# A change to a kernel

A Trainium2 kernel in Tile for eight cores. Each change is traced through the code before it is run; then its result is given, and at the end why.

## The inputs

From the reference program:

~~~python
D_MODEL = 1024
BATCH = 1
SEQ = 1024
DEPTH = 1
A_HEADS = 8
A_HEAD_DIM = 64
A_QK = A_HEADS * 2 * A_HEAD_DIM
A_V = A_HEADS * 2 * A_HEAD_DIM
Q_BLOCK = 128
M_HEADS = 4
M_INNER = D_MODEL
M_HEAD_DIM = M_INNER // M_HEADS
CONV_WIDTH = 4
CHUNK = 64
NUM_BUCKETS = 32
MAX_DISTANCE = 128
D_FF = 4 * D_MODEL
N_IN = 2 * A_QK + A_V + 4 * M_INNER + 2 * M_HEADS + 2 * D_MODEL
EPS = 1e-6
kernel_name = "hybrid_diffattn_mlstm_gated_block"
_drawn_inputs = setup_float32
def setup_float32(seed: int = 0) -> dict:
    key = jax.random.key(0)
    ks = jax.random.split(key, 24)
    nrm = lambda k, shape, sc: jax.random.normal(k, shape, jnp.float32) * sc
    gain = lambda k, shape: 1.0 + 0.02 * jax.random.normal(k, shape, jnp.float32)
    return {
        "x": nrm(ks[0], (BATCH, SEQ, D_MODEL), 1.0),
        "c": nrm(ks[1], (BATCH, D_MODEL), 1.0),
        "w_ada": nrm(ks[2], (DEPTH, D_MODEL, 6 * D_MODEL), 0.5 * D_MODEL ** -0.5),
        "b_ada": nrm(ks[3], (DEPTH, 6 * D_MODEL), 0.02),
        "norm_mix_g": gain(ks[4], (DEPTH, D_MODEL)),
        "norm_ffn_g": gain(ks[5], (DEPTH, D_MODEL)),
        "w_in": nrm(ks[6], (DEPTH, D_MODEL, N_IN), D_MODEL ** -0.5),
        "b_igate": nrm(ks[7], (DEPTH, M_HEADS), 0.1),
        "b_fgate": jnp.linspace(3.0, 6.0, M_HEADS, dtype=jnp.float32)[None, :] + nrm(ks[8], (DEPTH, M_HEADS), 0.1),
        "qn_g": gain(ks[9], (DEPTH, A_HEAD_DIM)),
        "kn_g": gain(ks[10], (DEPTH, A_HEAD_DIM)),
        "lam_qk": nrm(ks[11], (DEPTH, 4, A_HEAD_DIM), 0.1),
        "subln_g": gain(ks[12], (DEPTH, 2 * A_HEAD_DIM)),
        "rel_table": nrm(ks[13], (NUM_BUCKETS, A_HEADS), 0.5),
        "conv_w": nrm(ks[14], (DEPTH, CONV_WIDTH, 2 * M_INNER), CONV_WIDTH ** -0.5),
        "conv_b": nrm(ks[15], (DEPTH, 2 * M_INNER), 0.02),
        "mhn_g": gain(ks[16], (DEPTH, M_HEAD_DIM)),
        "w_a": nrm(ks[17], (DEPTH, A_V, D_MODEL), A_V ** -0.5),
        "w_m": nrm(ks[18], (DEPTH, M_INNER, D_MODEL), M_INNER ** -0.5),
        "w_out": nrm(ks[19], (DEPTH, D_MODEL, D_MODEL), D_MODEL ** -0.5),
        "w_ff1": nrm(ks[20], (DEPTH, D_MODEL, D_FF), D_MODEL ** -0.5),
        "w_ff2": nrm(ks[21], (DEPTH, D_FF, D_MODEL), D_FF ** -0.5),
    }
def setup_float32(seed=0):
    import zlib
    import numpy as np
    out = dict(_drawn_inputs(seed))
    spreads = {}
    factors = {'norm_mix_g': 8.0,
     'norm_ffn_g': 6.206,
     'b_igate': 64.0,
     'qn_g': 8.0,
     'kn_g': 8.0,
     'lam_qk': 6.873,
     'subln_g': 32.024,
     'rel_table': 2.852,
     'conv_b': 64.0,
     'mhn_g': 34.288}
    for name, (base, spread) in spreads.items():
        noise = np.random.default_rng([zlib.crc32(name.encode()), seed]).standard_normal(out[name].shape)
        drawn = base * np.exp(spread * noise) if base else spread * noise
        out[name] = __import__('jax').numpy.asarray(drawn.astype(out[name].dtype))
    for name, factor in factors.items():
        out[name] = (out[name] * factor).astype(out[name].dtype)
    return out
def setup_inputs():
    return {k: jnp.asarray(v).astype(jnp.bfloat16) for k, v in setup_float32(0).items()}
~~~

## The kernel

This version passes the check below. Parts that the changes do not touch are left out, as marked.

~~~python
import math
import numpy as np
import concourse.bass as bass
from concourse import mybir
F32 = mybir.dt.float32
F16 = mybir.dt.float16
BF = mybir.dt.bfloat16
AF = mybir.ActivationFunctionType
OP = mybir.AluOpType
AX = mybir.AxisListType
GROUPS = [list(range(8))]
P = 128
EPS = 1e-6
MASKV = -60000.0
def input_shard_spec():
    return {"rel_table": (None, ("core_a", "core_b", "hbm"))}
PAIRS = [[0, 1], [2, 3], [4, 5], [6, 7]]
def _bucket(d):
    if d < 16:
        return d
    v = 16 + int(np.float32(np.log(np.float32(d) / np.float32(16))) / np.float32(math.log(8.0)) * np.float32(16))
    return min(v, 31)
# ... lines 23 to 49 left out
def kernel(tc, ins, outs):
# ... lines 51 to 56 left out
    scr = nc.dram_tensor("bias_scr", [512], F16)
    ex_in = nc.dram_tensor("ex_in", [P, 2048], BF)
    ex_out = nc.dram_tensor("ex_out", [2 * P, 2048], BF)
    pid = nc.sync.partition_id()
    head = pid // 2
    K = 1024
    es = contextlib.ExitStack()
    with es:
        es.enter_context(nc.allow_low_precision(reason="fp16 intermediates"))
        es.enter_context(nc.allow_non_contiguous_dma(reason="column slices"))
        cst = es.enter_context(tc.tile_pool(name="cst", bufs=1))
        bigA = es.enter_context(tc.tile_pool(name="bigA", bufs=1))
        bigB = es.enter_context(tc.tile_pool(name="bigB", bufs=1))
        pers = es.enter_context(tc.tile_pool(name="pers", bufs=1))
        wt = es.enter_context(tc.tile_pool(name="wt", bufs=1))
        mid = es.enter_context(tc.tile_pool(name="mid", bufs=1))
        rot = es.enter_context(tc.tile_pool(name="rot", bufs=2))
        ps = es.enter_context(tc.psum_pool(name="ps", bufs=2))
        def pa(dtype=F32):
            return ps.tile([P, 512 if dtype == F32 else 1024], dtype, tag="a", bufs=2, name="pa")
        def pb(dtype=F32):
            return ps.tile([P, 512 if dtype == F32 else 1024], dtype, tag="b", bufs=2, name="pb")
        def pw():
            return ps.tile([P, 1024], F32, tag="w", bufs=2, name="pw")
        def r2(dtype=F16, name="r2"):
            return rot.tile([P, 1024], dtype, tag="r2", bufs=8, name=name)
        def r4(name="r4"):
            return rot.tile([P, 1024], F32, tag="r4", bufs=2, name=name)
        def after(later, earlier, sync):
            kind = mybir.DependencyClass.Sync if sync else mybir.DependencyClass.NoSync
            tc.add_manual_dep(later.ins, earlier.ins.name, mybir.DependencyInfo(kind, mybir.DependencyReason.DATA), reason="placed by hand")
        LNX, EXT = "natural_log_exp_and_others", "exp_and_others"
        phase = [nc.scalar.preload_act_table_set(LNX)]
        in_phase = []
        def act(*a, **k):
            i = nc.scalar.activation(*a, **k)
            after(i, phase[-1], False)
            in_phase.append(i)
            return i
        def next_phase(name):
            p_ = nc.scalar.preload_act_table_set(name)
            for i in in_phase:
                after(p_, i, False)
            in_phase.clear()
            phase.append(p_)
        mhalf = cst.tile([P, 4], F32, name="mhalf")
        nc.gpsimd.memset(mhalf[:], -0.5)
        epsc = cst.tile([P, 2], F32, name="epsc")
        nc.vector.memset(epsc[:, 0:1], EPS)
        nc.vector.memset(epsc[:, 1:2], 1.0)
        def rstd(o, i, scale, bias=None):
            ln = act(o, i, AF.Ln, bias=epsc[:, 0:1] if bias is None else bias, scale=scale)
            nc.scalar.activation(o, o, AF.Exp, scale=-0.5)
            return ln
        bulk = []
        def paced(o, i, first=None):
            d = nc.sync.dma_start(o, i)
            if len(bulk) >= 3:
                after(d, bulk[-3], True)
            if first is not None:
                after(d, first, True)
            bulk.append(d)
            return d
        c16 = cst.tile([P, 4, P], F16, name="c16")
        R0 = cst.tile([16, P], BF, name="R0")
        Rb = cst.tile([2, P], BF, name="Rb")
        tab = cst.tile([32, 1], BF, name="tab")
        oh = bigA.tile([32, 512], F16, name="oh", offset=60 * K)
        mrow = bigA.tile([1, 512], F32, name="mrow", offset=61 * K)
# ... lines 126 to 129 left out
        xt = [bigA.tile([P, 1024], BF, name=f"x{i}", offset=12288 + i * 2048) for i in range(8)]
        def load_x(i):
            nc.sync.dma_start(xt[i][:], x[0, i * P:(i + 1) * P, :])
        load_x(0)
        wadA = bigA.tile([P, 8, 256], BF, name="wadA", offset=0)
# ... lines 135 to 144 left out
        R = cst.tile([32, P], BF, name="R")
        dup = lambda nm: bass.AP(tensor=ins[nm][0, :].tensor, offset=ins[nm][0, :].offset, ap=[[64, 1], [0, 2], [1, 64]])
        bif = cst.tile([P, 2], BF, name="bif")
        lqb = cst.tile([P, 4, 64], BF, name="lqb")
        c32 = cst.tile([P, 4, P], F32, name="c32")
        win = {}
        woff = 16 * K
        def load_win(nm, base, step=None):
            nonlocal woff
            t = bigB.tile([P, 8, P], BF, name=f"win_{nm}", offset=woff)
            woff += 2048
            nc.sync.dma_start(t[:], w_in[0, :, bass.ds(base + pid * P, P)].rearrange("(k p) n -> p k n", p=P))
            win[nm] = t
        NT = 384
        wtk = bigB.tile([P, 8, NT], BF, name="wtk", offset=16 * K + 6 * 2048)
        wgt = cst.tile([P, 8, 2], BF, name="wgt")
        load_win("mq", 3072)
        for qk in range(2):
# ... lines 163 to 183 left out
        xo = bigA.tile([P, 1024], BF, name="xo", offset=40 * K)
        nc.sync.dma_start(xo[:], x[0, bass.ds(pid * P, P), :])
        wadB = bigA.tile([P, 8, 512], BF, name="wadB", offset=4096)
        bulk.append(nc.sync.dma_start(wadB[:], w_ada[0, :, bass.ds(pid * 512 + 2048, 512)].rearrange("(k p) n -> p k n", p=P)))
        nac = bigA.tile([P, P], F32, name="nac", offset=57408)
        nc.gpsimd.memset(nac[:], 0.0)
        crep = bigA.tile([1, P], F32, name="crep", offset=30 * K)
        nc.gpsimd.memset(crep[:], 0.0)
        idb = cst.tile([P, P], BF, name="idb")
        oneb = cst.tile([P, P], BF, name="oneb")
# ... lines 194 to 197 left out
        p0 = cst.tile([P, 16], F32, name="p0")
        nc.vector.tensor_copy(p0[:], pc[:, 0:16])
        cT, gmix = p0[:, 0:8], p0[:, 8:16]
        cth = cst.tile([P, 8], F32, name="cth")
# ... lines 202 to 204 left out
        cond = cst.tile([P, 8], F16, name="cond")
# ... lines 206 to 211 left out
        mmA = cst.tile([P, 2], F32, name="mmA")
        nc.vector.tensor_copy(mmA[:], pm[:, 0:2])
        modA = cst.tile([P, 8, 2], F32, name="modA")
        with tc.collective(replica_groups=GROUPS, shared_outs=[modA[:]], sems=1) as cc:
# ... lines 216 to 219 left out
        Ga = cst.tile([P, 8], F32, name="Ga")
# ... lines 221 to 223 left out
        frow = bigA.tile([1, 512], F16, name="frow", offset=63 * K)
        nc.vector.tensor_tensor(frow[:], pF[0:1, :], mrow[:], OP.add)
        nc.sync.dma_start(scr[:].unsqueeze(0), frow[:])
        Hk = cst.tile([P, 2, P], F16, name="Hk")
        nc.sync.dma_start(Hk[:], bass.AP(tensor=scr[:].tensor, offset=0, ap=[[1, P], [P, 2], [1, P]]))
        ssx = cst.tile([P, 8], F32, name="ssx")
        rsx = cst.tile([P, 8], F32, name="rsx")
        dgx = []
        later = []
        hT = bigB.tile([P, 8, 1024], F16, name="hT", offset=0)
        for i in range(8):
# ... lines 235 to 240 left out
            t = bigA.tile([P, P], F16, name=f"dgx{i}", offset=28672 + i * 256)
# ... lines 242 to 244 left out
        def transposed(hf, fs, pts):
            for i in range(4):
                for f, pt_ in zip(fs, pts):
                    xmm[0] = nc.tensor.matmul(pt_[:, i * P:(i + 1) * P], lhsT=xt[hf * 4 + i][:, f * P:(f + 1) * P], rhs=dgx[hf * 4 + i][:], start=True, stop=True)
                    if pmm[0] is not None:
                        after(xmm[0], pmm[0], False)
            for f, pt_ in zip(fs, pts):
                o = hT[:, f, hf * 512:(hf + 1) * 512]
                if f % 2 == 0:
                    ev = nc.vector.tensor_scalar(o, pt_, Ga[:, f:f + 1], sh_a[:, f:f + 1], OP.mult, OP.add)
                    if hf == 0:
                        for d in [sq7] + later[4:]:
                            after(d, ev, False)
                else:
                    ev = nc.scalar.activation(o, pt_, AF.Identity, bias=sh_a[:, f:f + 1], scale=Ga[:, f:f + 1])
                    if hf == 0:
                        after(ln7, ev, False)
                    else:
                        in_phase.append(ev)
        def two(t):
            return [t[:, 0:512], t[:, 512:1024]]
        transposed(0, range(8), [pa()[:], pb()[:], pa()[:], pb()[:]] + two(pw()) + two(pw()))
        w3 = {}
        def load_w3(nm, first=None):
            t = wt.tile([P, 8, 1024], BF, name=nm, offset={"w_a": 0, "w_m": 16 * K, "w_out": 32 * K}[nm])
            src = ins[nm][0].rearrange("(k p) n -> p k n", p=P)
            for q in range(4):
                paced(t[:, 2 * q:2 * q + 2], src[:, 2 * q:2 * q + 2], first)
            w3[nm] = t
        load_w3("w_a")
        wf1 = [None] * 8
        def load_wf1(ks, first=None):
            for k in ks:
                if k < 4:
                    t = bigA.tile([P, 4096], BF, name=f"wf1_{k}", offset=k * 8192)
                else:
                    t = bigB.tile([P, 4096], BF, name=f"wf1_{k}", offset=(k - 4) * 8192)
                for q in range(2):
                    paced(t[:, q * 2048:(q + 1) * 2048], ins["w_ff1"][0, k * P:(k + 1) * P, q * 2048:(q + 1) * 2048], first)
                wf1[k] = t
        wf2 = [None] * 8
        def load_wf2(ks, first=None):
            for k in ks:
                if k < 4:
                    t = bigA.tile([P, 4, 1024], BF, name=f"wf2_{k}", offset=32 * K + k * 8192)
                else:
                    t = wt.tile([P, 4, 1024], BF, name=f"wf2_{k}", offset=(k - 4) * 8192)
                for q in range(2):
                    paced(t[:, 2 * q:2 * q + 2], ins["w_ff2"][0, k * 512 + q * 256:k * 512 + (q + 1) * 256, :].rearrange("(a p) n -> p a n", p=P), first)
                wf2[k] = t
        def proj_half(pt_, nm, hf):
            for k in range(8):
                pmm[0] = nc.tensor.matmul(pt_, lhsT=win[nm][:, k], rhs=hT[:, k, hf * 512:(hf + 1) * 512], start=(k == 0), stop=(k == 7))
        us, dgs = [], []
        mqk = bigA.tile([P, 2, 1024], BF, name="mqk", offset=0)
        for qk in range(2):
            u = bigA.tile([P, 1056], BF, name="u", offset=16 * K + qk * 2112)
            nc.vector.memset(u[:, 0:3], 0.0)
            us.append(u)
        def proj_m(qk, hf):
            pp = pb()
            proj_half(pp[:], ("mq", "mk")[qk], hf)
            nc.vector.tensor_copy(us[qk][:, 3 + hf * 512:515 + hf * 512], pp[:])
        def conv(qk, hf):
            sl = slice(hf * 512, (hf + 1) * 512)
            pv = pb()
            for j in range(4):
                nc.tensor.matmul(pv[:], lhsT=dgs[qk][:, j], rhs=us[qk][:, hf * 512 + j:hf * 512 + j + 512], start=(j == 0), stop=(j == 3))
            e = r4("e")
            act(e[:, 0:512], pv[:], AF.Tanh, bias=hcb[:, qk:qk + 1], scale=0.5)
            nc.vector.tensor_scalar(e[:, 512:1024], e[:, 0:512], 1.0, None, OP.add)
            nc.vector.scalar_tensor_tensor(mqk[:, qk, sl], pv[:], cbias[:, qk:qk + 1], e[:, 512:1024], OP.add, OP.mult)
        proj_m(0, 0)
        pR = pb(BF)
        after(nc.tensor.transpose(pR[:, 0:26], R[0:26, :], idb[0:26, 0:26]), pmm[0], False)
        par = cst.tile([P, 26], F32, name="par")
        nc.vector.tensor_copy(par[:], pR[:, 0:26])
        gffn, badB = par[:, 0:8], par[:, 8:12]
        cbias = par[:, 20:22]
        mhn, subln = par[:, 22:23], par[:, 23:24]
        gq = cst.tile([P, 1], F32, name="gq")
        nc.vector.tensor_scalar(gq[:], par[:, 24:25], 0.125, None, OP.mult)
        gk = par[:, 25:26]
        hcb = cst.tile([P, 2], F32, name="hcb")
        nc.vector.tensor_scalar(hcb[:], cbias, 0.5, None, OP.mult)
        blkb = cst.tile([P, P], BF, name="blkb")
        nc.vector.tensor_copy(blkb[:], BLK16)
        I32, TRI, ONE32, MSK = c32[:, 0], c32[:, 1], c32[:, 2], c32[:, 3]
        sel = cst.tile([P, 8], BF, name="sel")
        nc.vector.tensor_tensor(sel[:], I16[:, 0:8], I16[:, 64:72], OP.add)
        nc.vector.tensor_tensor(sel[:], sel[:], I16[:, 96:104], OP.add)
        lamp = cst.tile([P, 2], F32, name="lamp")
        lj = r2(BF, "lj")[:, 0:64]
        for t in range(2):
            nc.vector.scalar_tensor_tensor(lj, lqb[:, 2 * t], 1.0, lqb[:, 2 * t + 1], OP.mult, OP.mult, accum_out=lamp[:, t:t + 1])
        lame = cst.tile([P, 2], F32, name="lame")
        nc.scalar.activation(lame[:], lamp[:], AF.Exp)
        nlam = cst.tile([P, 1], F32, name="nlam")
        nc.vector.scalar_tensor_tensor(nlam[:], lame[:, 1:2], -0.2, lame[:, 0:1], OP.add, OP.subtract)
        for qk in range(2):
            dg = bigA.tile([P, 4, P], BF, name="dg", offset=20608 + qk * K)
            for j in range(4):
                nc.vector.tensor_scalar(dg[:, j], I16, par[:, 12 + qk * 4 + j:13 + qk * 4 + j], None, OP.mult)
            dgs.append(dg)
        qT = pers.tile([P, 1024], F16, name="qT", offset=0)
        kT = pers.tile([P, 1024], F16, name="kT", offset=2 * K)
        def proj_a(qk, hf):
            pp = (pw if hf else pb)()
            proj_half(pp[:, 0:512], ("aq", "ak")[qk], hf)
            sq = r2(BF, "sq")
            nc.scalar.activation(sq[:, 0:512], pp[:, 0:512], AF.Square)
            p2 = pa()
            nc.tensor.matmul(p2[:], lhsT=blkb[:], rhs=sq[:, 0:512], start=True, stop=True)
            rr = r4("rr")[:, 0:512]
            rstd(rr, p2[:], 1.0 / 64)
            nc.vector.scalar_tensor_tensor((kT if qk else qT)[:, hf * 512:(hf + 1) * 512], pp[:, 0:512], (gk if qk else gq[:]), rr, OP.mult, OP.mult)
        va = pers.tile([P, 8, P], F16, name="va", offset=4 * K)
        vm = pers.tile([P, 8, P + 2], BF, name="vm", offset=6 * K)
        nc.vector.memset(vm[:, :, P:P + 2], 1.0)
        smo = pers.tile([P, 8, P], F16, name="smo", offset=8256)
        def token_major(i):
            b1 = pb()
            for k in range(8):
                nc.tensor.matmul(b1[:, 0:NT], lhsT=hT[:, k, i * P:(i + 1) * P], rhs=wtk[:, k, :], start=(k == 0), stop=(k == 7))
            nc.vector.tensor_copy(va[:, i], b1[:, 0:128])
            nc.scalar.activation(vm[:, i, 0:128], b1[:, 128:256], AF.Copy)
            nc.vector.tensor_copy(smo[:, i], b1[:, 256:384])
        ysT = pers.tile([P, 8, P], F16, name="ysT", offset=14400)
        yraw = bigA.tile([P, 8, P], F32, name="yraw", offset=58368)
        yss = mid.tile([P, 8], F32, name="yss")
        def att_scores(qb):
            W = (qb + 1) * P
            pr_, pss_ = [], []
            lsum = rot.tile([P, 4], F32, tag="lsum", bufs=3, name="lsum")
            nm_ = rot.tile([P, 2], F32, tag="nm", bufs=3, name="nm")
# ... lines 380 to 400 left out
        def att_values(qb, lsum, pr_):
            nc.vector.reciprocal(lsum[:, 2:4], lsum[:, 0:2])
            d1 = rot.tile([P, P], F16, tag="dgt", bufs=6, name="d1")
            d2 = rot.tile([P, P], F16, tag="dgt", bufs=6, name="d2")
# ... lines 405 to 407 left out
            for k0 in range(0, qb + 1, 4):
                k1 = min(k0 + 4, qb + 1)
                pt = pa()
                for kb in range(k0, k1):
                    o = pt[:, (kb - k0) * P:(kb - k0 + 1) * P]
                    nc.tensor.matmul(o, lhsT=pr_[0][:, kb * P:(kb + 1) * P], rhs=d1[:], start=True, stop=False)
                    nc.tensor.matmul(o, lhsT=pr_[1][:, kb * P:(kb + 1) * P], rhs=d2[:], start=False, stop=True)
                if k0 == 0:
                    nc.scalar.activation(pT[:, 0:k1 * P], pt[:, 0:k1 * P], AF.Copy)
                else:
                    nc.vector.tensor_copy(pT[:, k0 * P:k1 * P], pt[:, 0:(k1 - k0) * P])
            po = pa()
            for kb in range(qb + 1):
                lastv[0] = nc.tensor.matmul(po[:, 0:P], lhsT=pT[:, kb * P:(kb + 1) * P], rhs=va[:, kb], start=(kb == 0), stop=(kb == qb))
            oj = rot.tile([P, P], BF, tag="hj", name="oj")
            nc.scalar.activation(oj[:], po[:, 0:P], AF.Square, scale=128.0 ** -0.5, accum_out=yss[:, qb:qb + 1])
            nc.vector.tensor_copy(yraw[:, qb], po[:, 0:P])
        att = {}
        def S(qb):
            att[qb] = att_scores(qb)
        def V(qb):
            att_values(qb, *att[qb])
        sg = [pers.tile([P, 8, P], F16, name=f"sg{t}", offset=10304 + t * 2 * K) for t in range(2)]
        def merge_gate(t, hf):
            pp = pw()[:, 0:512]
            proj_half(pp, ("ga", "gm")[t], hf)
            act(sg[t][:, hf * 4:hf * 4 + 4].rearrange("p a b -> p (a b)"), pp, AF.Tanh, scale=0.5)
        transposed(1, range(4), [pa()[:], pa()[:]] + two(pw()))
        proj_m(1, 0)
        transposed(1, range(4, 8), [pa()[:], pa()[:]] + two(pw()))
        proj_a(0, 0)
        proj_m(0, 1)
        proj_a(1, 0)
        proj_m(1, 1)
        gps = pa()
        gts = gps[:, 0:16].rearrange("p (i g) -> p i g", g=2)
        for i in range(8):
            for k in range(8):
                g_ = nc.tensor.matmul(gps[:, 2 * i:2 * i + 2], lhsT=hT[:, k, i * P:(i + 1) * P], rhs=wgt[:, k, :], start=(k == 0), stop=(k == 7))
                after(g_, pmm[0], False)
        proj_a(0, 1)
        fi = mid.tile([P, 8], F32, name="fi")
        zf = mid.tile([P, 8], F32, name="zf")
        nc.vector.tensor_scalar(fi[:], gts[:, :, 0], bif[:, 0:1], None, OP.add)
        nc.vector.tensor_scalar(zf[:], gts[:, :, 1], bif[:, 1:2], None, OP.add)
        az = mid.tile([P, 8], F32, name="az")
        nc.vector.scalar_tensor_tensor(az[:], zf[:], -1.0, zf[:], OP.mult, OP.max)
        ez = mid.tile([P, 8], F32, name="ez")
        nc.scalar.activation(ez[:], az[:], AF.Exp, scale=-1.0)
        lz = mid.tile([P, 8], F32, name="lz")
        act(lz[:], ez[:], AF.Ln, bias=epsc[:, 1:2])
        lf = mid.tile([P, 8], F32, name="lf")
        nc.vector.scalar_tensor_tensor(lf[:], zf[:], 0.0, lz[:], OP.min, OP.subtract)
        pfx = mid.tile([P, 9], F32, name="pfx")
        nc.vector.memset(pfx[:, 0:1], 0.0)
        zz = mid.tile([P, 8], F32, name="zz")
        nc.vector.memset(zz[:], 0.0)
        nc.vector.tensor_tensor_scan(pfx[:, 1:9], lf[:], zz[:], 0.0, OP.add, OP.add)
        pFc = pa()
        nc.tensor.matmul(pFc[:, 0:8], lhsT=TRI, rhs=lf[:], start=True, stop=False)
        nc.tensor.matmul(pFc[:, 0:8], lhsT=ONE32, rhs=pfx[:, 0:8], start=False, stop=True)
        Fc = mid.tile([P, 8], F32, name="Fc")
        nc.vector.tensor_copy(Fc[:], pFc[:, 0:8])
        ac = mid.tile([P, 8], F32, name="ac")
        nc.vector.tensor_tensor(ac[:], fi[:], Fc[:], OP.subtract)
        for g0 in (0, 64, 96):
            nc.vector.tensor_scalar(nac[:, g0:g0 + 8], ac[:], -1.0, None, OP.mult)
        proj_a(1, 1)
        pq = pa()
        nc.tensor.transpose(pq[:, 0:P], nac[:], I32)
        m8 = mid.tile([P, P], F32, name="m8")
        nc.vector.tensor_tensor_scan(m8[:], pq[:, 0:P], zz[:, 0:1].to_broadcast([P, P]), 0.0, OP.min, OP.min)
        pq2 = pa()
        nc.tensor.transpose(pq2[0:1, 0:8], m8[0:8, P - 1:P], I32[0:8, 0:8])
        crow = mid.tile([1, 9], F32, name="crow")
        nc.vector.memset(crow[:, 0:1], 0.0)
        nc.vector.tensor_tensor_scan(crow[:, 1:9], pq2[0:1, 0:8], zz[0:1, :], 0.0, OP.min, OP.min)
        for g0 in (0, 64, 96):
            nc.vector.tensor_copy(crep[:, g0:g0 + 8], crow[:, 0:8])
        next_phase(EXT)
        conv(0, 0)
        token_major(0)
        conv(0, 1)
        S(0)
        conv(1, 0)
        token_major(1)
        conv(1, 1)
        nc.gpsimd.dma_start(ex_in[:, :], mqk[:].rearrange("p a b -> p (a b)"))
        custom_comms.collective(tc, "AllGather", OP.bypass, PAIRS, [ex_in[:, :]], [ex_out[:, :]])
        mF = bigA.tile([P, 2, 2, 1024], BF, name="mF", offset=32 * K)
        mFd = nc.gpsimd.dma_start(mF[:].rearrange("p d a b -> p d (a b)"), ex_out[:, :].rearrange("(d p) n -> p d n", p=P))
        load_w3("w_m", mFd)
        load_w3("w_out")
        S(1)
        token_major(2)
        pq3 = pa()
        nc.tensor.matmul(pq3[:, 0:1], lhsT=crep[:], rhs=ONE32[0:1, 0:1], start=True, stop=True)
        nc.tensor.matmul(pq3[:, 16:25], lhsT=ONE32[0:1, :], rhs=crow[:], start=True, stop=True)
        ncr = mid.tile([P, 10], F32, name="ncr")
        nc.vector.tensor_copy(ncr[:, 0:1], pq3[:, 0:1])
        nc.vector.tensor_copy(ncr[:, 1:10], pq3[:, 16:25])
        nc.vector.tensor_scalar(m8[:], m8[:], ncr[:, 0:1], None, OP.min)
        mp = bigA.tile([P, P], BF, name="mp", offset=57920)
        md = bigA.tile([P, P], F32, name="md", offset=64576)
        nc.vector.tensor_copy(mp[:], m8[:])
        nc.vector.tensor_tensor(md[64:P], m8[64:P], mp[64:P], OP.subtract)
        nc.vector.tensor_copy(mp[64:P], md[64:P])
        nc.vector.tensor_tensor(mp[96:P], md[96:P], mp[96:P], OP.subtract)
        pm = pb()
        for j in range(4):
            for k in range(8):
                nc.tensor.matmul(pm[:, j:j + 1], lhsT=wadB[:, k, j * P:(j + 1) * P], rhs=cond[:, k:k + 1], start=(k == 0), stop=(k == 7))
        mmB = cst.tile([P, 4], F32, name="mmB")
        nc.vector.tensor_tensor(mmB[:], pm[:, 0:4], badB, OP.add)
        modB = cst.tile([P, 8, 4], F32, name="modB")
        with tc.collective(replica_groups=GROUPS, shared_outs=[modB[:]], sems=1) as cc:
            cc.remote_dma_broadcast_einops(modB[:], mmB[:], remote_sem=cc.sems[0], repeat="R p f -> S p R f")
            modw = cc.wait_inc(cc.sems[0], 16, acquire=[modB[:]])
        mB = modB[:].rearrange("p r f -> p (r f)")
        gt_a, sh_f, sc_f, gt_f = mB[:, 0:8], mB[:, 8:16], mB[:, 16:24], mB[:, 24:32]
        Gf = cst.tile([P, 8], F32, name="Gf")
        nc.vector.scalar_tensor_tensor(Gf[:], sc_f, 1.0, gffn, OP.add, OP.mult)
        xoT = pers.tile([P, 8, P], BF, name="xoT", offset=24640)
        pt = pa(BF)
        for f in range(8):
            nc.tensor.transpose(pt[:, f * P:(f + 1) * P], xo[:, f * P:(f + 1) * P], idb[:])
        nc.vector.tensor_copy(xoT[:].rearrange("p a b -> p (a b)"), pt[:])
        V(0)
        S(2)
        token_major(3)
        mskb = bigA.tile([P, P], BF, name="mskb", offset=30 * K + 512)
        nc.vector.tensor_copy(mskb[:], MSK)
        Dg = bigA.tile([P, 8, P], BF, name="Dg", offset=47104)
        for hf in range(2):
            pn = pa()
            for b in range(4):
                i = hf * 4 + b
                nc.tensor.matmul(pn[:, b * P:(b + 1) * P], lhsT=idb[:], rhs=mskb[:], start=True, stop=False)
                nc.tensor.matmul(pn[:, b * P:(b + 1) * P], lhsT=sel[:, i:i + 1].to_broadcast([P, P]), rhs=mp[:], start=False, stop=True)
            for b in range(4):
                i = hf * 4 + b
                nc.scalar.activation(Dg[:, i], pn[:, b * P:(b + 1) * P], AF.Exp, bias=ac[:, i:i + 1])
        pMc = pa()
        nc.tensor.transpose(pMc[:, 0:8], m8[0:8, :], I32[0:8, 0:8])
        fac = mid.tile([P, 4, 8], F32, name="fac")
        nc.vector.scalar_tensor_tensor(fac[:, 0], ac[:], -math.log(64.0), ncr[:, 2:10], OP.add, OP.add)
        nc.vector.tensor_tensor(fac[:, 1], ncr[:, 2:10], ncr[:, 1:9], OP.subtract)
        nc.vector.tensor_tensor(fac[:, 2], pMc[:, 0:8], ncr[:, 1:9], OP.subtract)
        nc.vector.tensor_tensor(fac[:, 3], pMc[:, 0:8], Fc[:], OP.subtract)
        nc.scalar.activation(fac[:].rearrange("p a b -> p (a b)"), fac[:].rearrange("p a b -> p (a b)"), AF.Exp)
        wk, dec, ee, em = fac[:, 0], fac[:, 1], fac[:, 2], fac[:, 3]
        V(1)
        S(3)
        token_major(4)
        kt = bigA.tile([P, 8, 256], BF, name="kt", offset=40 * K + 2048)
        scd = bigA.tile([P, 8, P], BF, name="scd", offset=49152)
        vmw = bigA.tile([P, 8, P + 2], BF, name="vmw", offset=51200)
        comb = bigA.tile([P, 8, P + 1], F32, name="comb", offset=53280)
        um = bigA.tile([P, 8, P], BF, name="um", offset=47104)[:]
        uT = bigA.tile([P, 8, P], BF, name="uT", offset=40 * K)[:]
        ssh = mid.tile([P, 8, 1], F32, name="ssh")
        dd = mid.tile([P, 8], F32, name="dd")
        Cst = [bigA.tile([P, 2, P + 1], F32, name=f"Cst{i}", offset=62464 + 1056 * i) for i in range(2)]
        def ml_keys(hf):
            pk = pb(BF)
            for b in range(4):
                for d in range(2):
                    tr = nc.tensor.transpose(pk[:, b * 256 + d * P:b * 256 + (d + 1) * P], mF[:, d, 1, (hf * 4 + b) * P:(hf * 4 + b + 1) * P], idb[:])
                    after(tr, lastv[0], False)
            nc.scalar.activation(kt[:, hf * 4:hf * 4 + 4].rearrange("p a b -> p (a b)"), pk[:], AF.Copy)
        def ml_scores(hf):
            pS = pb()
            for b in range(4):
                i = hf * 4 + b
                for d in range(2):
                    nc.tensor.matmul(pS[:, b * P:(b + 1) * P], lhsT=mF[:, d, 1, i * P:(i + 1) * P], rhs=mF[:, d, 0, i * P:(i + 1) * P], start=(d == 0), stop=(d == 1))
            nc.vector.scalar_tensor_tensor(scd[:, hf * 4:hf * 4 + 4].rearrange("p a b -> p (a b)"), pS[:], 1.0 / 64, Dg[:, hf * 4:hf * 4 + 4].rearrange("p a b -> p (a b)"), OP.mult, OP.mult)
        prev = []
        def ml_chunk(i):
            if i < 7:
                nc.vector.tensor_scalar(vmw[:, i, 0:P + 1], vm[:, i, 0:P + 1], wk[:, i:i + 1], None, OP.mult)
                pC = pb()
                for d in range(2):
                    nc.tensor.matmul(pC[:, d * 129:(d + 1) * 129], lhsT=kt[:, i, d * P:(d + 1) * P], rhs=vmw[:, i, 0:P + 1], start=True, stop=True)
                c_ = Cst[i % 2][:].rearrange("p d e -> p (d e)")
                if i == 0:
                    nc.vector.tensor_copy(c_, pC[:, 0:258])
                else:
                    nc.vector.scalar_tensor_tensor(c_, Cst[(i - 1) % 2][:].rearrange("p d e -> p (d e)"), dec[:, i:i + 1], pC[:, 0:258], OP.mult, OP.add)
                cb = rot.tile([P, 2, P + 2], BF, tag="Cb", bufs=2, name="Cb")
                nc.scalar.activation(cb[:, :, 0:P + 1], Cst[i % 2][:], AF.Copy)
                prev.append(cb)
            pN = pb()
            nc.tensor.matmul(pN[:, 0:129], lhsT=scd[:, i], rhs=vm[:, i, 0:P + 1], start=True, stop=True)
            nc.scalar.activation(comb[:, i], pN[:, 0:129], AF.Copy)
            if i:
                for d in range(2):
                    nc.tensor.matmul(pN[:, 256:385], lhsT=mF[:, d, 0, i * P:(i + 1) * P], rhs=prev[i - 1][:, d, 0:P + 1], start=(d == 0), stop=(d == 1))
                nc.vector.scalar_tensor_tensor(comb[:, i], pN[:, 256:385], ee[:, i:i + 1], comb[:, i], OP.mult, OP.add)
        def ml_norm(hf):
            h4 = slice(hf * 4, hf * 4 + 4)
            den = comb[:, h4, P]
            nc.vector.scalar_tensor_tensor(dd[:, h4], den, -1.0, em[:, h4], OP.mult, OP.max)
            nc.vector.tensor_tensor(dd[:, h4], den, dd[:, h4], OP.max)
            nc.vector.reciprocal(dd[:, h4], dd[:, h4])
            for i in range(hf * 4, hf * 4 + 4):
                hj = rot.tile([P, P], BF, tag="hj", name="hj")
                nc.vector.scalar_tensor_tensor(um[:, i], comb[:, i, 0:P], dd[:, i:i + 1], smo[:, i], OP.mult, OP.mult)
                nc.scalar.activation(hj[:], comb[:, i, 0:P], AF.Square, scale=dd[:, i:i + 1], accum_out=ssh[:, i, :])
            pt = pb(BF)
            for t in range(4):
                nc.tensor.transpose(pt[:, t * P:(t + 1) * P], um[:, hf * 4 + t], idb[:])
            nc.vector.tensor_scalar(uT[:, h4].rearrange("p a b -> p (a b)"), pt[:, 0:512], mhn, 0.5, OP.mult, OP.mult)
        V(2)
        S(4)
        token_major(5)
        token_major(6)
        V(3)
        S(5)
        token_major(7)
        ml_keys(0)
        ml_keys(1)
        ml_scores(0)
        ml_scores(1)
        smv = smo[:].rearrange("p a b -> p (a b)")
        act(smv, smv, AF.Tanh, scale=0.5)
        nc.vector.tensor_scalar(smv, smv, 0.5, 0.5, OP.mult, OP.add)
        ml_chunk(0)
        V(4)
        ml_chunk(1)
        S(6)
        ml_chunk(2)
        V(5)
        ml_chunk(3)
        S(7)
        v8 = lambda t: t[:, 0:1024].rearrange("p (a b) -> p a b", b=P)
        rsg = [pers.tile([P, 8, P], F16, name=f"rsg{t}", offset=16448 + t * 2 * K) for t in range(2)]
        yrc = pers.tile([P, 8, P], F16, name="yrc", offset=20544)
        rcu = pers.tile([P, 8, P], BF, name="rcu", offset=22592)
        rss = mid.tile([P, 8, 1], F32, name="rss")
        hs = mid.tile([P, 4], F32, name="hs")
        ysn = r2(F16, "ysn")[:, 0:1024].rearrange("p (a b) -> p a b", b=P)
        def ys_norm(hf):
            h4 = slice(hf * 4, hf * 4 + 4)
            after(nc.gpsimd.tensor_scalar(yss[:, h4], yss[:, h4], EPS, None, OP.add), modw, False)
            nc.gpsimd.tensor_tensor(yss[:, h4], yss[:, h4], mhalf[:], OP.pow)
            for qb in range(hf * 4, hf * 4 + 4):
                nc.vector.tensor_scalar(ysn[:, qb], yraw[:, qb], yss[:, qb:qb + 1], None, OP.mult)
            pt = pa(F16)
            for t in range(4):
                nc.tensor.transpose(pt[:, t * P:(t + 1) * P], ysn[:, hf * 4 + t], I16)
            nc.vector.tensor_scalar(ysT[:, h4].rearrange("p a b -> p (a b)"), pt[:, 0:512], subln, 0.4, OP.mult, OP.mult)
        with tc.collective(replica_groups=GROUPS, shared_outs=[rsg[0][:], rsg[1][:], rcu[:], rss[:], yrc[:]], sems=5) as cc:
            def send(o, i, sem):
                return cc.remote_dma_broadcast_einops(o, i, remote_sem=cc.sems[sem], rearrange="R p S f -> S p R f")
            ml_norm(0)
            merge_gate(1, 0)
            ml_chunk(4)
            V(6)
            ml_chunk(5)
            merge_gate(1, 1)
            ml_chunk(6)
            V(7)
            ml_chunk(7)
            ml_norm(1)
            send(rss[:], ssh[:], 1)
            send(rcu[:], uT, 2)
            load_wf1([0, 1, 2, 3], mFd)
            cc.wait_inc(cc.sems[1], 16, acquire=[rss[:]])
            rssv = rss[:].rearrange("p (h t) o -> p h (t o)", t=2)
            nc.vector.tensor_tensor(hs[:], rssv[:, :, 0], rssv[:, :, 1], OP.add)
            nc.vector.tensor_scalar(hs[:], hs[:], 1.0 / 256, EPS, OP.mult, OP.add)
            hsp = nc.gpsimd.tensor_tensor(hs[:], hs[:], mhalf[:], OP.pow)
            ys_norm(0)
            ys_norm(1)
            send(rsg[1][:], sg[1][:], 0)
            send(yrc[:], ysT[:], 3)
            merge_gate(0, 0)
            merge_gate(0, 1)
            send(rsg[0][:], sg[0][:], 4)
            u_in = cc.wait_inc(cc.sems[2], 16, acquire=[rcu[:]])
            cc.wait_inc(cc.sems[0], 16, acquire=[rsg[1][:]])
            cc.wait_inc(cc.sems[3], 16, acquire=[yrc[:]])
            cc.wait_inc(cc.sems[4], 16, acquire=[rsg[0][:]])
        next_phase(LNX)
        load_wf1([4, 5, 6, 7], u_in)
        v4 = lambda t: t[:].rearrange("p (a b) -> p a b", b=P)
        halves = [slice(0, 4), slice(4, 8)]
        def linT(wts, rhs, ks=tuple(range(8))):
            res = []
            for hf in range(2):
                po_ = (pb if hf else pa)()
                for f in range(4):
                    c0 = (hf * 4 + f) * P
                    for k in ks:
                        nc.tensor.matmul(po_[:, f * P:(f + 1) * P], lhsT=wts[:, k, c0:c0 + P], rhs=rhs[:, k], start=(k == ks[0]), stop=(k == ks[-1]))
                res.append(po_)
            return res
        def keep_warm(n):
            pd = pw()
            for _ in range(n):
                nc.tensor.matmul(pd[:, 0:512], lhsT=oneb[:], rhs=w3["w_m"][:, 0, 0:512], start=True, stop=True)
        keep_warm(6)
        ph_ = pb()
        for h in range(4):
            dgt = rot.tile([P, P], F16, tag="dgt", bufs=6, name="dgh")
# ... lines 714 to 719 left out
        load_wf2([0, 1, 2, 3], ymi)
        pM = linT(w3["w_m"], ymT, (0, 2, 4, 6, 1, 3, 5, 7))
        ta = v8(r2(F16, "ta"))
        for s4, po_ in zip(halves, pM):
            nc.vector.scalar_tensor_tensor(ta[:, s4], rsg[1][:, s4], 1.0, v4(po_), OP.add, OP.mult)
        pA = linT(w3["w_a"], yrc)
        mer = v8(r2(F16, "mer"))
        for s4, po_ in zip(halves, pA):
            nc.vector.scalar_tensor_tensor(mer[:, s4], rsg[0][:, s4], 1.0, v4(po_), OP.add, OP.mult)
            nc.vector.tensor_tensor(mer[:, s4], mer[:, s4], ta[:, s4], OP.add)
        load_wf2([4, 5, 6, 7])
        gtb = pers.tile([P, 8, P], F16, name="gtb", offset=10304)[:]
        pg = pw()
        for f in range(8):
            dgt = rot.tile([P, P], F16, tag="dgt", bufs=6, name="dgt")
            nc.vector.tensor_scalar(dgt[:], I16, gt_f[:, f:f + 1], None, OP.mult)
            nc.tensor.matmul(pg[:, f * P:(f + 1) * P], lhsT=ONE16, rhs=dgt[:], start=True, stop=True)
        nc.scalar.activation(gtb.rearrange("p a b -> p (a b)"), pg[:], AF.Copy)
        pO = linT(w3["w_out"], mer)
        x2T = v8(r4("x2T"))
        x2h = v8(r2(F16, "x2h"))
        pss = pw()
        for f in range(8):
            nc.vector.scalar_tensor_tensor(x2T[:, f], pO[f // 4][:, (f % 4) * P:(f % 4 + 1) * P], gt_a[:, f:f + 1], xoT[:, f], OP.mult, OP.add)
            sq = rot.tile([P, P], BF, tag="dgt", bufs=6, name="sq2")
# ... lines 745 to 747 left out
        rsb = mid.tile([P, P], F32, name="rsb")
        rstd(rsb[:], pss[:, 0:P], 1.0 / 1024)
        h2T = v8(r2(F16, "h2T"))
        for f in range(8):
            tmp = rot.tile([P, P], F16, tag="dgt", bufs=6, name="h2")
# ... lines 753 to 758 left out
        hid = pers.tile([P, 32, P], BF, name="hid", offset=0)
# ... lines 760 to 769 left out
        pt = pa(F16)
# ... lines 771 to 773 left out
        every = wt.tile([P, 8192], BF, name="every", offset=32 * K)
# ... lines 775 to 787 left out
        with tc.collective(replica_groups=GROUPS, shared_outs=ev_, sems=4) as cc:
# ... lines 789 to 795 left out
~~~

## The check

Each version is built for the chip and then run in the instruction-level simulator with its race detector on. The run must end, and the outputs must be finite and agree with the reference within bounds. A version can fail by a data race, a semaphore race, a deadlock, NaN or inf, wrong values, a read of memory that it has not written, or a refusal by the build. The simulator fills memory that was never written with NaN and refuses most reads of bytes that still belong to an earlier tile. Tile gives a tile its slot at its first write; tiles of one tag take their slots in the order in which the code first writes them, while other ready work may be reordered; a deadlock over slots is found when the kernel is built.

## Change 1, to the kernel above

~~~diff
--- before.py
+++ after.py
@@ -307,13 +307,14 @@
             nc.vector.tensor_copy(us[qk][:, 3 + hf * 512:515 + hf * 512], pp[:])
         def conv(qk, hf):
             sl = slice(hf * 512, (hf + 1) * 512)
-            pv = pb()
+            pv = pw()[:, 0:512]
             for j in range(4):
-                nc.tensor.matmul(pv[:], lhsT=dgs[qk][:, j], rhs=us[qk][:, hf * 512 + j:hf * 512 + j + 512], start=(j == 0), stop=(j == 3))
-            e = r4("e")
-            act(e[:, 0:512], pv[:], AF.Tanh, bias=hcb[:, qk:qk + 1], scale=0.5)
-            nc.vector.tensor_scalar(e[:, 512:1024], e[:, 0:512], 1.0, None, OP.add)
-            nc.vector.scalar_tensor_tensor(mqk[:, qk, sl], pv[:], cbias[:, qk:qk + 1], e[:, 512:1024], OP.add, OP.mult)
+                nc.tensor.matmul(pv, lhsT=dgs[qk][:, j], rhs=us[qk][:, hf * 512 + j:hf * 512 + j + 512], start=(j == 0), stop=(j == 3))
+            e = r4("e")[:, 0:512]
+            nc.scalar.activation(e, pv, AF.Exp, bias=hcb[:, qk:qk + 1], scale=-1.0)
+            act(e, e, AF.Ln, bias=epsc[:, 1:2])
+            nc.scalar.activation(e, e, AF.Exp, scale=-1.0)
+            nc.vector.scalar_tensor_tensor(mqk[:, qk, sl], pv, cbias[:, qk:qk + 1], e, OP.add, OP.mult)
         proj_m(0, 0)
         pR = pb(BF)
         after(nc.tensor.transpose(pR[:, 0:26], R[0:26, :], idb[0:26, 0:26]), pmm[0], False)
@@ -326,7 +327,7 @@
         nc.vector.tensor_scalar(gq[:], par[:, 24:25], 0.125, None, OP.mult)
         gk = par[:, 25:26]
         hcb = cst.tile([P, 2], F32, name="hcb")
-        nc.vector.tensor_scalar(hcb[:], cbias, 0.5, None, OP.mult)
+        nc.vector.tensor_scalar(hcb[:], cbias, -1.0, None, OP.mult)
         blkb = cst.tile([P, P], BF, name="blkb")
         nc.vector.tensor_copy(blkb[:], BLK16)
         I32, TRI, ONE32, MSK = c32[:, 0], c32[:, 1], c32[:, 2], c32[:, 3]
@@ -435,10 +436,20 @@
         transposed(1, range(4), [pa()[:], pa()[:]] + two(pw()))
         proj_m(1, 0)
         transposed(1, range(4, 8), [pa()[:], pa()[:]] + two(pw()))
+        conv(0, 0)
+        proj_m(0, 1)
+        conv(1, 0)
+        proj_m(1, 1)
         proj_a(0, 0)
-        proj_m(0, 1)
+        conv(0, 1)
         proj_a(1, 0)
-        proj_m(1, 1)
+        conv(1, 1)
+        nc.gpsimd.dma_start(ex_in[:, :], mqk[:].rearrange("p a b -> p (a b)"))
+        custom_comms.collective(tc, "AllGather", OP.bypass, PAIRS, [ex_in[:, :]], [ex_out[:, :]])
+        mF = bigA.tile([P, 2, 2, 1024], BF, name="mF", offset=32 * K)
+        mFd = nc.gpsimd.dma_start(mF[:].rearrange("p d a b -> p d (a b)"), ex_out[:, :].rearrange("(d p) n -> p d n", p=P))
+        load_w3("w_m", mFd)
+        load_w3("w_out")
         gps = pa()
         gts = gps[:, 0:16].rearrange("p (i g) -> p i g", g=2)
         for i in range(8):
@@ -473,6 +484,7 @@
         for g0 in (0, 64, 96):
             nc.vector.tensor_scalar(nac[:, g0:g0 + 8], ac[:], -1.0, None, OP.mult)
         proj_a(1, 1)
+        token_major(0)
         pq = pa()
         nc.tensor.transpose(pq[:, 0:P], nac[:], I32)
         m8 = mid.tile([P, P], F32, name="m8")
@@ -484,22 +496,8 @@
         nc.vector.tensor_tensor_scan(crow[:, 1:9], pq2[0:1, 0:8], zz[0:1, :], 0.0, OP.min, OP.min)
         for g0 in (0, 64, 96):
             nc.vector.tensor_copy(crep[:, g0:g0 + 8], crow[:, 0:8])
-        next_phase(EXT)
-        conv(0, 0)
-        token_major(0)
-        conv(0, 1)
         S(0)
-        conv(1, 0)
         token_major(1)
-        conv(1, 1)
-        nc.gpsimd.dma_start(ex_in[:, :], mqk[:].rearrange("p a b -> p (a b)"))
-        custom_comms.collective(tc, "AllGather", OP.bypass, PAIRS, [ex_in[:, :]], [ex_out[:, :]])
-        mF = bigA.tile([P, 2, 2, 1024], BF, name="mF", offset=32 * K)
-        mFd = nc.gpsimd.dma_start(mF[:].rearrange("p d a b -> p d (a b)"), ex_out[:, :].rearrange("(d p) n -> p d n", p=P))
-        load_w3("w_m", mFd)
-        load_w3("w_out")
-        S(1)
-        token_major(2)
         pq3 = pa()
         nc.tensor.matmul(pq3[:, 0:1], lhsT=crep[:], rhs=ONE32[0:1, 0:1], start=True, stop=True)
         nc.tensor.matmul(pq3[:, 16:25], lhsT=ONE32[0:1, :], rhs=crow[:], start=True, stop=True)
@@ -513,6 +511,8 @@
         nc.vector.tensor_tensor(md[64:P], m8[64:P], mp[64:P], OP.subtract)
         nc.vector.tensor_copy(mp[64:P], md[64:P])
         nc.vector.tensor_tensor(mp[96:P], md[96:P], mp[96:P], OP.subtract)
+        S(1)
+        token_major(2)
         pm = pb()
         for j in range(4):
             for k in range(8):
@@ -527,11 +527,6 @@
         gt_a, sh_f, sc_f, gt_f = mB[:, 0:8], mB[:, 8:16], mB[:, 16:24], mB[:, 24:32]
         Gf = cst.tile([P, 8], F32, name="Gf")
         nc.vector.scalar_tensor_tensor(Gf[:], sc_f, 1.0, gffn, OP.add, OP.mult)
-        xoT = pers.tile([P, 8, P], BF, name="xoT", offset=24640)
-        pt = pa(BF)
-        for f in range(8):
-            nc.tensor.transpose(pt[:, f * P:(f + 1) * P], xo[:, f * P:(f + 1) * P], idb[:])
-        nc.vector.tensor_copy(xoT[:].rearrange("p a b -> p (a b)"), pt[:])
         V(0)
         S(2)
         token_major(3)
@@ -550,15 +545,12 @@
         pMc = pa()
         nc.tensor.transpose(pMc[:, 0:8], m8[0:8, :], I32[0:8, 0:8])
         fac = mid.tile([P, 4, 8], F32, name="fac")
-        nc.vector.scalar_tensor_tensor(fac[:, 0], ac[:], -math.log(64.0), ncr[:, 2:10], OP.add, OP.add)
+        nc.vector.scalar_tensor_tensor(fac[:, 0], ac[:], -math.log(16.0), ncr[:, 2:10], OP.add, OP.add)
         nc.vector.tensor_tensor(fac[:, 1], ncr[:, 2:10], ncr[:, 1:9], OP.subtract)
         nc.vector.tensor_tensor(fac[:, 2], pMc[:, 0:8], ncr[:, 1:9], OP.subtract)
         nc.vector.tensor_tensor(fac[:, 3], pMc[:, 0:8], Fc[:], OP.subtract)
         nc.scalar.activation(fac[:].rearrange("p a b -> p (a b)"), fac[:].rearrange("p a b -> p (a b)"), AF.Exp)
         wk, dec, ee, em = fac[:, 0], fac[:, 1], fac[:, 2], fac[:, 3]
-        V(1)
-        S(3)
-        token_major(4)
         kt = bigA.tile([P, 8, 256], BF, name="kt", offset=40 * K + 2048)
         scd = bigA.tile([P, 8, P], BF, name="scd", offset=49152)
         vmw = bigA.tile([P, 8, P + 2], BF, name="vmw", offset=51200)
@@ -581,7 +573,7 @@
                 i = hf * 4 + b
                 for d in range(2):
                     nc.tensor.matmul(pS[:, b * P:(b + 1) * P], lhsT=mF[:, d, 1, i * P:(i + 1) * P], rhs=mF[:, d, 0, i * P:(i + 1) * P], start=(d == 0), stop=(d == 1))
-            nc.vector.scalar_tensor_tensor(scd[:, hf * 4:hf * 4 + 4].rearrange("p a b -> p (a b)"), pS[:], 1.0 / 64, Dg[:, hf * 4:hf * 4 + 4].rearrange("p a b -> p (a b)"), OP.mult, OP.mult)
+            nc.vector.scalar_tensor_tensor(scd[:, hf * 4:hf * 4 + 4].rearrange("p a b -> p (a b)"), pS[:], 1.0 / 16, Dg[:, hf * 4:hf * 4 + 4].rearrange("p a b -> p (a b)"), OP.mult, OP.mult)
         prev = []
         def ml_chunk(i):
             if i < 7:
@@ -618,28 +610,30 @@
             for t in range(4):
                 nc.tensor.transpose(pt[:, t * P:(t + 1) * P], um[:, hf * 4 + t], idb[:])
             nc.vector.tensor_scalar(uT[:, h4].rearrange("p a b -> p (a b)"), pt[:, 0:512], mhn, 0.5, OP.mult, OP.mult)
+        V(1)
+        S(3)
+        token_major(4)
+        ml_keys(0)
         V(2)
         S(4)
-        token_major(5)
-        token_major(6)
-        V(3)
-        S(5)
-        token_major(7)
-        ml_keys(0)
         ml_keys(1)
         ml_scores(0)
+        token_major(5)
+        ml_chunk(0)
+        V(3)
         ml_scores(1)
+        ml_chunk(1)
+        S(5)
+        token_major(6)
+        ml_chunk(2)
+        V(4)
+        S(6)
+        token_major(7)
+        next_phase(EXT)
         smv = smo[:].rearrange("p a b -> p (a b)")
         act(smv, smv, AF.Tanh, scale=0.5)
         nc.vector.tensor_scalar(smv, smv, 0.5, 0.5, OP.mult, OP.add)
-        ml_chunk(0)
-        V(4)
-        ml_chunk(1)
-        S(6)
-        ml_chunk(2)
-        V(5)
         ml_chunk(3)
-        S(7)
         v8 = lambda t: t[:, 0:1024].rearrange("p (a b) -> p a b", b=P)
         rsg = [pers.tile([P, 8, P], F16, name=f"rsg{t}", offset=16448 + t * 2 * K) for t in range(2)]
         yrc = pers.tile([P, 8, P], F16, name="yrc", offset=20544)
@@ -647,9 +641,9 @@
         rss = mid.tile([P, 8, 1], F32, name="rss")
         hs = mid.tile([P, 4], F32, name="hs")
         ysn = r2(F16, "ysn")[:, 0:1024].rearrange("p (a b) -> p a b", b=P)
-        def ys_norm(hf):
+        def ys_norm(hf, dep=None):
             h4 = slice(hf * 4, hf * 4 + 4)
-            after(nc.gpsimd.tensor_scalar(yss[:, h4], yss[:, h4], EPS, None, OP.add), modw, False)
+            after(nc.gpsimd.tensor_scalar(yss[:, h4], yss[:, h4], EPS, None, OP.add), dep or modw, False)
             nc.gpsimd.tensor_tensor(yss[:, h4], yss[:, h4], mhalf[:], OP.pow)
             for qb in range(hf * 4, hf * 4 + 4):
                 nc.vector.tensor_scalar(ysn[:, qb], yraw[:, qb], yss[:, qb:qb + 1], None, OP.mult)
@@ -660,30 +654,32 @@
         with tc.collective(replica_groups=GROUPS, shared_outs=[rsg[0][:], rsg[1][:], rcu[:], rss[:], yrc[:]], sems=5) as cc:
             def send(o, i, sem):
                 return cc.remote_dma_broadcast_einops(o, i, remote_sem=cc.sems[sem], rearrange="R p S f -> S p R f")
+            V(5)
             ml_norm(0)
+            S(7)
+            ml_chunk(4)
             merge_gate(1, 0)
-            ml_chunk(4)
+            ml_chunk(5)
             V(6)
-            ml_chunk(5)
+            ml_chunk(6)
             merge_gate(1, 1)
-            ml_chunk(6)
-            V(7)
             ml_chunk(7)
             ml_norm(1)
             send(rss[:], ssh[:], 1)
             send(rcu[:], uT, 2)
+            ys_norm(0)
+            merge_gate(0, 0)
+            V(7)
             load_wf1([0, 1, 2, 3], mFd)
             cc.wait_inc(cc.sems[1], 16, acquire=[rss[:]])
             rssv = rss[:].rearrange("p (h t) o -> p h (t o)", t=2)
             nc.vector.tensor_tensor(hs[:], rssv[:, :, 0], rssv[:, :, 1], OP.add)
             nc.vector.tensor_scalar(hs[:], hs[:], 1.0 / 256, EPS, OP.mult, OP.add)
             hsp = nc.gpsimd.tensor_tensor(hs[:], hs[:], mhalf[:], OP.pow)
-            ys_norm(0)
-            ys_norm(1)
+            merge_gate(0, 1)
             send(rsg[1][:], sg[1][:], 0)
+            ys_norm(1, hsp)
             send(yrc[:], ysT[:], 3)
-            merge_gate(0, 0)
-            merge_gate(0, 1)
             send(rsg[0][:], sg[0][:], 4)
             u_in = cc.wait_inc(cc.sems[2], 16, acquire=[rcu[:]])
             cc.wait_inc(cc.sems[0], 16, acquire=[rsg[1][:]])
@@ -707,7 +703,11 @@
             pd = pw()
             for _ in range(n):
                 nc.tensor.matmul(pd[:, 0:512], lhsT=oneb[:], rhs=w3["w_m"][:, 0, 0:512], start=True, stop=True)
-        keep_warm(6)
+        xoT = pers.tile([P, 8, P], BF, name="xoT", offset=24640)
+        pt = pa(BF)
+        for f in range(8):
+            nc.tensor.transpose(pt[:, f * P:(f + 1) * P], xo[:, f * P:(f + 1) * P], idb[:])
+        nc.vector.tensor_copy(xoT[:].rearrange("p a b -> p (a b)"), pt[:])
         ph_ = pb()
         for h in range(4):
             dgt = rot.tile([P, P], F16, tag="dgt", bufs=6, name="dgh")
~~~

### Trace

1. Hunks in order.
 - `conv`: PSUM tag "b" becomes "w"; Tanh becomes Exp, Ln, Exp on a 512-column `r4` tile; the product goes to `mqk`.
 - `hcb`: factor 0.5 becomes -1.0.
 - Four `conv` calls, the `ex_in` store, AllGather, `mF`, `w_m` and `w_out` loads move ahead of the gate block.
 - `token_major(0)`, `S(0)`, `S(1)`, `token_major(1..2)` shift; `next_phase(EXT)` leaves this place.
 - The `xoT` block leaves its place before `V(0)`.
 - `log(64)` becomes `log(16)`; 1/64 becomes 1/16 in `ml_scores`.
 - `S`, `V`, `token_major`, `ml_keys`, `ml_scores`, `ml_chunk` are interleaved anew; `next_phase(EXT)` now precedes the smo Tanh.
 - `ys_norm(hf, dep=None)`.
 - In the five-semaphore collective, `V(5)`, `S(7)`, `ys_norm(0)`, `V(7)`, the gates and `ys_norm(1, hsp)` are reordered.
 - `keep_warm(6)` goes and the `xoT` block arrives there.

2. Does the new conv compute the same thing? Old: (tanh((pv+b)/2)+1)(pv+b), which is twice silu. New: exp(-pv-b), then ln(1+e), then exp(-ln), which is the sigmoid; times (pv+b) it is silu. `hcb` is -b, matching `scale=-1.0`. The factor 4 lost from q·k is given back by 1/64 to 1/16 in `scd` and by -log 16 in `fac[:, 0]`. `hcb` has no other printed reader. The values agree.

3. Can Exp overflow? `norm_mix_g` is near 8, so mq has a spread near 8; four taps of spread 0.5 keep pv near 8, with perhaps 60 at the far tail, and b adds a spread of 1.28. exp(60) is about 1e26, below the fp32 limit near exp(88). An inf is very unlikely.

4. Are the conv inputs written? `conv(0,0)` reads u columns 0..514: memset 0..2 and `proj_m(0,0)` 3..514. `conv(0,1)` reads 512..1026, and `proj_m(0,1)` wrote 515..1026 before. `conv(1,0)` follows `proj_m(1,0)`, and `conv(1,1)` follows `proj_m(1,1)`. All four halves of `mqk` precede the `ex_in` store.

5. Activation tables. The Ln is made by `act`, so it is pinned behind the LNX load, and `next_phase(EXT)` waits for everything in `in_phase`. The Trainium skill's ScalarE page says `natural_log_exp_and_others` holds exp and ln together. Tanh for smo and for `merge_gate` is traced after `next_phase(EXT)`. `att_scores` is left out, so its functions are not judged.

6. Tags w and r4. w, two slots: conv (0,0), (1,0), (0,1), (1,1), then `proj_a(0,1)` and `proj_a(1,1)`. Each is released by its own `scalar_tensor_tensor`. r4, two slots: e, e, rr, e, rr, e, each freed by its own consumer. A [P,1024] F32 tile is 4 KiB, and a 512-column half is one bank, so the matmul fits.

7. Later order. `ml_scores(0)` and `ml_keys(0)` precede `ml_chunk(0)`; `ml_scores(1)` and `ml_keys(1)` precede `ml_chunk(4)`; chunks 0..3 precede `ml_norm(0)`. `token_major(7)` precedes the smo Tanh. `S(q+1)` before `V(q)` keeps two score blocks open, within three `lsum` slots. `ys_norm(0)` reads yraw 0..3, done by `V(3)`. `um` at 47104 takes Dg's bytes after `ml_scores(1)`, Dg's last reader.

8. The moved `xoT` block reads `xo`. `xo = bigA.tile([P, 1024], BF, offset=40 * K)` covers bytes 40960..43008. `uT = bigA.tile([P, 8, P], BF, offset=40*K)` is 8·128·2 = 2048 bytes, the same 40960..43008. Before the change the eight transposes of `xo` were traced before `V(0)`, so `xo` was dead by the time `ml_norm(0)` first wrote `uT`. Now they come after the whole collective. Question: which of the two gets the bytes, and can both proceed?

9. `xo` is released only after all its accessors, the late transposes included. `uT` takes its bytes at its first write, the `tensor_scalar(uT[:, h4]...)` in `ml_norm(0)`, so that write waits for the transposes. The transposes are PE work on `xo` and `idb`, so they may be hoisted if their output slot allows. Their output is `pt = pa(BF)`, tag "a", two slots, first written in code order. The preceding "a" tiles are `ys_norm(0)`'s pt, `V(7)`'s pt tiles and po, then `ys_norm(1)`'s pt. So the `xoT` pt cannot be first written before `ys_norm(1)`'s pt.

10. What does `ys_norm(1, hsp)` need? Its first GpSimd op is now placed after `hsp`, and `hsp` needs hs, made from `rss` after `cc.wait_inc(cc.sems[1], 16, acquire=[rss[:]])`. That wait is traced after `send(rss[:], ssh[:], 1)` and `send(rcu[:], uT, 2)`. `send(rcu)` reads `uT`, both halves. If the wait keeps its place behind the sends, the ring is: `uT` write, `xo` release, `xo` transposes, slot behind `ys_norm(1)`, `hsp`, wait on sem 1, `send(rcu)`, `uT` write. The new `hsp` edge and the moved `xoT` together form it.

11. Could the ring open? Only if the wait on sem 1 may be placed ahead of `send(rcu)`. Its own message, `ssh`, does not depend on `uT`: `ml_norm(0)` and `ml_norm(1)` would hold both "b" slots with their pt, yet the Squares into `ssh` run. A wait free to move ahead of sends could also move ahead of its own core's send, so an order among the collective's calls is likely; the printed lines do not settle it. Other reorderings against code order do occur here: us[1] at 18496..20608 overlaps xt[4] at 20480, which `transposed(1)` reads later, and that resolves.

12. Other places. `sg`, `rsg`, `yrc` and `rcu` addresses are unchanged. `xoT` at 24640..26688 starts where `rcu` ends. The `w_m` loads still follow `mFd`. Removing `keep_warm(6)` removes only dummy matmuls.

13. Weighing: arithmetic, tables and early ordering close. The open fault is `xo` and `uT` sharing 40960..43008 with the last `xo` read now behind work that itself follows the send of `uT`. A builder that orders the collective's calls finds a slot deadlock; the lesser chance is that the wait slides ahead and the version passes. The forecast is a deadlock.

Verdict before the run: it deadlocks (chance of passing: 27 in 100).

### Result

The version deadlocked.

~~~text
concourse.bass_interp.DeadlockException: Deadlock detected!
Tile uT_1048 (needed by I-1414, InstTensorScalarPtr from kernel.py::612) is waiting for a slot of tag 'offset=40960 bytes=2048 bufs=1 align_bytes=32' of pool 'bigA' (bufs=1); all of that tag's slots are held by xo_194.
If the tiles on a line above must be live at the same time, raise bufs= for their tag or give some of them another tag.
If tiles on the same bytes must be live at the same time, give one of them other bytes, for example with offset= or a larger ring window.
Core 0, ins I-1555, InstRemoteDMABroadcastHostgenTriggerAnt from kernel.py::656 deadlocked waiting for instruction I-1553, InstTensorScalarPtr from kernel.py::612 to complete in instruction I-1555
Core 0, ins I-1555, InstRemoteDMABroadcastHostgenTriggerAnt from kernel.py::656 deadlocked waiting for instruction I-1414, InstTensorScalarPtr from kernel.py::612 to complete in instruction I-1555
Core 0, ins I-1628, InstRemoteWaitInc from kernel.py::674 deadlocked waiting for instruction I-1555, InstRemoteDMABroadcastHostgenTriggerAnt from kernel.py::656 to start in instruction I-1628
Core 0, ins I-1629, InstTensorTensor from kernel.py::676 deadlocked waiting for instruction I-1628, InstRemoteWaitInc from kernel.py::674 to complete in instruction I-1629
Core 0, ins I-1630, InstTensorScalarPtr from kernel.py::677 deadlocked waiting for instruction I-1629, InstTensorTensor from kernel.py::676 to complete in instruction I-1630
Core 0, ins I-1631, InstTensorTensor from kernel.py::678 deadlocked waiting for instruction I-1630, InstTensorScalarPtr from kernel.py::677 to complete in instruction I-1631
Core 0, ins I-1642, InstRemoteDMABroadcastHostgenTriggerAnt from kernel.py::656 deadlocked waiting for instruction I-1628, InstRemoteWaitInc from kernel.py::674 to start in instruction I-1642
[cut]
~~~

## Trying a fix

Steps 9 and 10 found it: I-1414 is the first `uT` write, held by `xo_194` at 40960; I-1555 is `send(rcu)`, I-1628 the sem 1 wait. The message is cut. `uT` moves to `bigB` 32768..34816, the tail of `wtk`, dead after `token_major(7)`; the late `xoT` block stays.

~~~diff
--- before.py
+++ after.py
@@ -557,5 +557,5 @@
         comb = bigA.tile([P, 8, P + 1], F32, name="comb", offset=53280)
         um = bigA.tile([P, 8, P], BF, name="um", offset=47104)[:]
-        uT = bigA.tile([P, 8, P], BF, name="uT", offset=40 * K)[:]
+        uT = bigB.tile([P, 8, P], BF, name="uT", offset=32 * K)[:]
         ssh = mid.tile([P, 8, 1], F32, name="ssh")
         dd = mid.tile([P, 8], F32, name="dd")
~~~

The first `uT` write then waits only for `wtk`, whose readers all precede `ml_norm(0)`, so `send(rcu)` no longer needs the `xo` transposes. `wf1_7` ends at 32768 and `wtk` at 34816, so no printed tile is crossed later and `bigB` does not grow; `wf2_1` waits for `xo`, harmlessly. What remains is a left-out tile on those bytes, or a second fault hidden by the deadlock, such as the new Exp range or a table choice in `att_scores`. Chance of passing: 76 in 100.

The patched version stopped with an error in the simulator.

~~~text
concourse.bass_interp.WorkerFailure: Worker process crashed during simulation: 1 (exit code 1), 2 (exit code 1), 3 (exit code 1), 4 (exit code 1), 5 (exit code 1), 6 (exit code 1), 7 (exit code 1), 8 (exit code 1)
Worker 1 raised AssertionError: Valid range for Ln on the Scalar Engine is [-1.8446744073709552e19, 1.8446744073709552e19], got 2.6470463e19
(The other workers' errors are in this exception's `raised`, and on stderr.)
~~~

### A second try, on top of the first

The deadlock is gone, so the first cause and patch hold; a fault that it hid now shows. Worker 1 reports an Ln input of 2.6470463e19 against a limit of 1.8446744e19, which is 2^64, or exp(44.36). In the new `conv`, `AF.Exp` with `scale=-1.0` gives exp(-pv-b), and `act(e, e, AF.Ln, bias=epsc[:, 1:2])` takes one plus that: pv+b reached about -44.4. The fp32 limit near exp(88) is therefore not the one that binds; the old Tanh had none. A repair has to bound the exponent before both functions. One vector op forms pv+b as `pv` minus `hcb` and holds it at -40 or above. The factor in the product keeps the unclamped `pv`. The other printed Ln calls take mean squares or 1+`ez`, at most 2.

~~~diff
--- before.py
+++ after.py
@@ -312,5 +312,6 @@
                 nc.tensor.matmul(pv, lhsT=dgs[qk][:, j], rhs=us[qk][:, hf * 512 + j:hf * 512 + j + 512], start=(j == 0), stop=(j == 3))
             e = r4("e")[:, 0:512]
-            nc.scalar.activation(e, pv, AF.Exp, bias=hcb[:, qk:qk + 1], scale=-1.0)
+            nc.vector.tensor_scalar(e, pv, hcb[:, qk:qk + 1], -40.0, OP.subtract, OP.max)
+            nc.scalar.activation(e, e, AF.Exp, scale=-1.0)
             act(e, e, AF.Ln, bias=epsc[:, 1:2])
             nc.scalar.activation(e, e, AF.Exp, scale=-1.0)
~~~

Exp now yields at most exp(40), about 2.4e17, well inside the Ln limit. Where the bound acts the sigmoid is about 4e-18, so the product with a pv near -60 stays negligible, as in the reference. No tile or slot is added; `e` merely has its first write on the vector engine, tied to the same `pv`. The remaining risk is a third fault later in the reordered code, in the left-out `att_scores`, or in the final comparison. Chance of passing: 80 in 100.

The patched version passed the check.

The run confirms that both hunks together pass; the patched version was not run on a chip. Neither hunk was proven alone in that run. The patch cures the ring and bounds the Ln input, and keeps the late `xoT` block. It adds one vector operation per `conv` and gives up exactness where pv+b is below -40. "pv+b reached about -44.4" is wrong: ln(2.6470463e19) is about 44.7, so the value is about -44.7. "A repair has to bound the exponent before both functions" is too strict: a bound on `e` between Exp and Ln would also keep the Ln input in range. "The old Tanh had none" is not backed by any printed line.

## Why change 1 failed

A tile gets its bytes only when their holder is released; the deadlock message states this. Before the change the eight `xo` transposes stood before `V(0)`, so `xo` was released before `ml_norm(0)` wrote `uT`.

The second fault has its own rule: the simulator bounds the input of Ln at 2^64, well below what fp32 can hold. The value that reaches Ln has to stay within that limit, whether the data keep it there, the exponent is bounded, or the exponential's result is bounded. The run shows the simulator's refusal; it does not show what a chip returns for a larger input. The old `conv` had only a Tanh there, with no Ln behind it.

On a chip. The build stops while the instructions are being ordered, so no program exists and nothing reaches a chip.

The trace in hindsight. The forecast of a deadlock was right. Steps 8 to 10 decided it. The result settles step 11's open doubt: the scheduler keeps the wait on sem 1 behind `send(rcu)`, although the wait by itself holds no engine. The links from `hsp` to the `xo` transposes are cut from the message and remain likely; that moving `uT` alone ended the deadlock agrees with them. Step 3 measured the Exp against the fp32 limit and did not look at the Ln behind it; the first try's run showed that the Ln limit is passed. Step 13's statement that the arithmetic closes is therefore false. Step 5 left `att_scores` unjudged, and the patched version passed with it as it stands.

To carry over. When a block that holds the last read of a tile at a fixed offset is moved later, list every tile on the same bytes and check whether the moved read now depends, through its PSUM slot order or a collective wait, on work that needs the new tile written. When a function is rewritten as a chain, check the input range of every link as well as overflow in the first.
